# A change to a kernel

A Trainium2 kernel in Tile. Each change is traced through the code before it is run; then its result is given, and at the end why.

## The inputs

From the reference program:

~~~python
D_MODEL = 1024
BATCH = 1
SEQ = 512
DEPTH = 2
HEAD_DIM = 64
N_SLOTS = 8
DILATED_GROUPS = ((128, 1), (512, 4), (2048, 16))
N_GROUPS = len(DILATED_GROUPS)
HALF_SPAN = 64
BLK = 64
ATT_WIDTH = N_SLOTS * HEAD_DIM
QKV_WIDTH = N_GROUPS * 3 * ATT_WIDTH
ALIBI_MAX = 8.0
POOL_WINDOWS = (2, 4, 8, 16)
POOL_GROUP = 128
POOL_WIDTH = len(POOL_WINDOWS) * POOL_GROUP
IN_WIDTH = QKV_WIDTH + POOL_WIDTH + 2 * D_MODEL
D_FF = -(-8 * D_MODEL // (3 * 256)) * 256
ALPHA = (2 * DEPTH) ** 0.25
BETA = (8 * DEPTH) ** -0.25
LN_EPS = 1e-5
N_MOD = 6
kernel_name = "hybrid_dilated_attn_pool_deepnorm_adaln"
_drawn_inputs = setup_inputs
def setup_inputs(seed: int = 0) -> dict:
    key = jax.random.key(seed)
    ks = jax.random.split(key, 20)
    f32 = jnp.float32
    nrm = lambda k, shape, s: jax.random.normal(k, shape, f32) * s
    L = DEPTH
    return {
        "x": nrm(ks[0], (BATCH, SEQ, D_MODEL), 1.0),
        "c": nrm(ks[1], (BATCH, D_MODEL), 1.0),
        "w_ada": nrm(ks[2], (L, D_MODEL, N_MOD * D_MODEL), 0.2 * D_MODEL ** -0.5),
        "b_ada": nrm(ks[3], (L, N_MOD * D_MODEL), 0.01),
        "w_in": nrm(ks[4], (L, D_MODEL, IN_WIDTH), D_MODEL ** -0.5),
        "w_pool_mix": nrm(ks[5], (L, len(POOL_WINDOWS), POOL_GROUP, POOL_GROUP), POOL_GROUP ** -0.5),
        "pool_scale": 1.0 + nrm(ks[6], (L, POOL_WIDTH), 0.1),
        "w_att_out": nrm(ks[7], (L, ATT_WIDTH, D_MODEL), ATT_WIDTH ** -0.5),
        "w_pool_out": nrm(ks[8], (L, POOL_WIDTH, D_MODEL), POOL_WIDTH ** -0.5),
        "w_o": nrm(ks[9], (L, D_MODEL, D_MODEL), BETA * D_MODEL ** -0.5),
        "ln1_g": 1.0 + nrm(ks[10], (L, D_MODEL), 0.05),
        "ln1_b": nrm(ks[11], (L, D_MODEL), 0.02),
        "w_ffn_in": nrm(ks[12], (L, D_MODEL, 2 * D_FF), D_MODEL ** -0.5),
        "w_ffn_out": nrm(ks[13], (L, D_FF, D_MODEL), BETA * D_FF ** -0.5),
        "ln2_g": 1.0 + nrm(ks[14], (L, D_MODEL), 0.05),
        "ln2_b": nrm(ks[15], (L, D_MODEL), 0.02),
    }
def setup_inputs(seed=0):
    import zlib
    import numpy as np
    out = dict(_drawn_inputs(seed))
    spreads = {}
    factors = {'b_ada': 6.908}
    for name, (base, spread) in spreads.items():
        noise = np.random.default_rng([zlib.crc32(name.encode()), seed]).standard_normal(out[name].shape)
        drawn = base * np.exp(spread * noise) if base else spread * noise
        out[name] = __import__('jax').numpy.asarray(drawn.astype(out[name].dtype))
    for name, factor in factors.items():
        out[name] = (out[name] * factor).astype(out[name].dtype)
    return out
~~~

## The kernel

This version passes the check below. Parts that the changes do not touch are left out, as marked.

~~~python
import math
from contextlib import ExitStack
import numpy as np
import concourse.bacc as bacc
import concourse.bass as bass
import concourse.tile as tile
from concourse import mybir
from concourse._compat import with_exitstack
from concourse.bass_utils import run_bass_kernel_spmd
F32 = mybir.dt.float32
F32R = mybir.dt.float32r
AF = mybir.ActivationFunctionType
ALU = mybir.AluOpType
D = 1024
S = 512
L = 2
HD = 64
NH = 8
NG = 3
RATES = (1, 4, 16)
SPAN = 64
ATT = NH * HD
WINDOWS = (2, 4, 8, 16)
DFF = 2816
P = 128
KD = D // P
KF = DFF // P
NT = S // P
ALPHA = (2 * L) ** 0.25
EPS = 1e-5
NEG = -1e30
NRES = 5
TAIL_MIX = "g0 c0 a1 c0 c0 b1 c1 a2 c0 c0 c1 c0 c1 b2 c2 a3 c1 c1 h c2 h c1 c2 h h b3 c3 h h y c2 c2 c3 c2 c3 y c3 c3 c3"
TAIL_FFN = "g0 h h c0 h g1 c0 h c1 c0 c1 g2 c0 c0 c2 g3 h c0 c1 h h c2 h c1 c1 c3 c1 c2 c3 y y c2 c2 c3 c2 y c3 c3 c3"
TAIL_END = "g0 c0 g1 c0 c1 g2 c1 c2 e3 c2 c3 c3"
NBR = 3
NW = 8
def slope(g, h):
    return 2.0 ** (-8.0 * (8 * g + h + 1) / 24.0)
class Net:
    def __init__(self, ctx, tc, a):
        self.tc = tc
        self.nc = tc.nc
        self.a = a
        pool = lambda name, bufs, **k: ctx.enter_context(tc.tile_pool(name=name, bufs=bufs, **k))
        self.cst = pool("cst", 1)
        self.sb = pool("sb", 1)
        self.ps = pool("ps", 1, space=bass.MemoryType.PSUM)
        self.dr = pool("dr", 1, space=bass.MemoryType.DRAM)
        self.n = 0
# ... lines 51 to 56 left out
    def chunks(self):
        a, out = self.a, []
        res = lambda k: "w" if k < 4 else "g"
        for l in range(L):
            out += [(a["w_in"][l, k], res(k) if l == 0 else res(7 - k), -1) for k in range(KD)]
            out += [(a["w_in"][l, k], "w") for k in range(8, 12)]
            out += [(a["w_in"][l, k], "w") for k in range(36, 40)]
            out += [(a["w_in"][l, k], "w") for k in range(12, 36)]
            for m in range(8):
                if m % 2 == 0:
                    out.append((a["w_pool_out"][l, m // 2], "w"))
                out.append((a["w_in"][l, 48 + m], "w"))
            for m in range(8):
                if m % 2 == 0:
                    out.append((a["w_att_out"][l, m // 2], "w"))
                out.append((a["w_in"][l, 40 + m], "w"))
            out += [(a["w_o"][l, k], "w" if 3 <= k < 7 else "g", 2 * l) for k in range(KD)]
            out += [(a["w_ffn_in"][l, m], "w" if m < 4 or m >= 2 * NBR else "g", -1 if m < 2 * NBR else None) for m in range(2 * KF)]
            out += [(a["w_ffn_out"][l, k], res(k - KF + NRES) if k >= KF - NRES else "w", 2 * l + 1) for k in range(KF)]
        return out
    def prefetch(self, loads, splits, scales=None):
        n = len(self.plan)
        scales = max(splits, scales or splits)
        loads = max(loads, scales)
        info = lambda i: (self.plan[i] + (None,))[2]
        for i in range(min(n, self.pos + loads)):
            if i not in self.raws and i not in self.ready:
                self.raws[i] = self.chunk(self.plan[i][0])
        for i in range(min(n, self.pos + scales)):
            if i in self.raws and i not in self.scaled and info(i) is not None and info(i) >= 0:
                assert not self.ada
                self.scaled.add(i)
                self.nc.gpsimd.tensor_mul(self.raws[i], self.raws[i], self.gate[info(i)][0])
        for i in range(min(n, self.pos + splits)):
            if i not in self.ready:
                raw = self.raws.pop(i)
                if self.plan[i][1] == "w":
                    hi, lo = (self.t("w", [P, D], F32R, NW) for _ in range(2))
                else:
                    hi, lo = self.g([P, D], F32R), self.g([P, D], F32R)
                self.split(hi, lo, raw, info(i) == -1)
                self.ready[i] = (hi, lo)
    def weights(self, loads=7, splits=3):
        self.prefetch(max(loads, 1), max(splits, 1), loads - 1)
        w = self.ready[self.pos]
        self.ready[self.pos] = True
        self.pos += 1
        return w
    def defer(self, n, fn):
        self.later.append([n, fn])
# ... lines 107 to 119 left out
    def drain(self):
        while self.later or self.attn or self.ada:
            self.slot()
    def name(self, s):
        self.n += 1
        return f"{s}_{self.n}"
    def t(self, tag, shape, dt, bufs):
        return self.sb.tile(shape, dt, tag=tag, name=self.name(tag), bufs=bufs)
    def g(self, shape=(P, 2, S), dt=F32):
        return self.t("g", list(shape), dt, 23)
    def bank(self, tag="mm"):
        return self.ps.tile([P, S], F32, tag=tag, name=self.name(tag), bufs={"mm": 4, "s": 2, "pt": 2}[tag])
    def consts(self):
        nc, a = self.nc, self.a
        self.ident = self.cst.tile([P, P], F32, name="ident")
        self.eps = self.cst.tile([P, 1], F32, name="eps")
        self.silc = self.cst.tile([P, D], F32, name="silc")
        self.tab = self.cst.tile([P, 4, 256], F32, name="tab")
        self.qsc = self.cst.tile([P, 8], F32, name="qsc")
        self.edge = self.cst.tile([P, 4, 2, 8], F32, name="edge")
        self.bcol = self.cst.tile([P, L, 48], F32, name="bcol")
        self.pcol = self.cst.tile([P, L, 4], F32, name="pcol")
        self.mod = self.cst.tile([P, L, 48], F32, name="modc")
# ... lines 143 to 145 left out
        nc.gpsimd.dma_start(out=self.ident, in_=a["k_ident"])
        nc.gpsimd.dma_start(out=self.bcol, in_=a["b_col"])
        one = self.cst.tile([1, P], F32, name="one")
        nc.vector.memset(one, 1.0)
        nc.scalar.activation(self.row, self.row, AF.Silu)
        nc.scalar.activation(self.t("nm", [P, 1], F32, 4), self.eps, AF.Sqrt)
        self.sbank = [self.bank() for _ in range(2)]
        for hf in range(2):
            nc.tensor.matmul(self.sbank[hf], lhsT=one, rhs=self.row[:, hf * S : hf * S + S], start=True, stop=True)
        b1 = self.bcol[:, :, 0:32].rearrange("p l (k e) -> p l k e", e=2)[:, :, :, 1]
        for b in (b1, self.bcol[:, :, 32:48]):
            nc.gpsimd.tensor_scalar(b, b, 1.0, None, op0=ALU.add)
    def more_consts(self):
        nc, a = self.nc, self.a
        nc.gpsimd.dma_start(out=self.qsc, in_=a["k_qsc"])
        nc.gpsimd.dma_start(out=self.tab, in_=a["k_tab"])
        nc.gpsimd.dma_start(out=self.edge, in_=a["k_edge"])
        nc.gpsimd.dma_start(out=self.pcol, in_=a["p_col"])
    def chunk(self, src):
        raw = self.t("raw", [P, D], F32, 7)
        self.nc.sync.dma_start(out=raw, in_=src)
        return raw
    def split(self, dst_hi, dst_lo, src, pool=False):
        self.nc.scalar.copy(dst_hi, src)
        (self.nc.gpsimd if pool else self.nc.vector).tensor_sub(dst_lo, src, dst_hi.bitcast(F32))
    def ada_load(self, l, m):
        return self.chunk(self.a["w_ada"][l, m])
    def ada_part(self, l, m, raw):
        self.nc.vector.scalar_tensor_tensor(raw, raw, 1.0, self.silc, op0=ALU.mult, op1=ALU.mult, accum_out=self.mod[:, l, m : m + 1])
    def ada_bias(self, l, m, n):
        c = slice(m, m + n)
        self.nc.vector.tensor_add(self.mod[:, l, c], self.mod[:, l, c], self.bcol[:, l, c])
    def ada_run(self, lc, mc, lg, mg, out):
        nc = self.nc
        cols = [(lc, mc + i) for i in range(16)] if lc < L else []
        jobs = cols + [(lg, mg + i) for i in range(KD)]
        raws = {}
        for i in range(len(jobs) + 1):
            if i < len(jobs):
                raws[i] = self.ada_load(*jobs[i])
            if i >= 1:
                self.ada_part(*jobs[i - 1], raws.pop(i - 1))
            if i and i == len(cols):
                self.ada_bias(lc, mc, 16)
            yield
        self.ada_bias(lg, mg, KD)
        yield
        pt = self.bank("pt")
        nc.tensor.transpose(pt[0:KD, 0:P], self.mod[:, lg, mg : mg + KD], self.ident)
        gr = self.t("gr", [KD, P], F32, 1)
        nc.vector.tensor_copy(gr, pt[0:KD, 0:P])
        d = self.dr.tile([1, D], F32, tag="dg", name=self.name("dg"), bufs=2)
        nc.gpsimd.dma_start(out=d.rearrange("o (k p) -> (o k) p", k=KD), in_=gr)
        row = self.g([P, D])
        nc.gpsimd.dma_start(out=row, in_=d.broadcast_to([P, D]))
        out.append(row)
    def mm3(self, out, whi, wlo, xhi, xlo, first, last):
        mm = self.nc.tensor.matmul
        mm(out, lhsT=whi, rhs=xhi, start=first, stop=False)
        mm(out, lhsT=whi, rhs=xlo, start=False, stop=False)
        mm(out, lhsT=wlo, rhs=xhi, start=False, stop=last)
    def proj(self, out, w, x, ks, woff=0, cols=slice(None)):
        hi, lo = w
        for i, k in enumerate(ks):
            o = woff + i * P
            xk = x(k)
            self.mm3(out[:, cols], hi[:, o : o + P], lo[:, o : o + P], xk[:, 0, cols], xk[:, 1, cols], i == 0, i == len(ks) - 1)
    def rstd(self, ss, n=1):
        nc = self.nc
        r = self.t("rs", [P, n], F32, 4)
        ve = self.t("ve", [P, n], F32, 4)
        tmp = self.t("nt", [P, n], F32, 4)
        nc.scalar.activation(r, ss, AF.Sqrt, bias=self.eps, scale=1.0 / D)
        nc.vector.tensor_scalar(ve, ss, 1.0 / D, EPS, op0=ALU.mult, op1=ALU.add)
        nc.vector.reciprocal(r, r)
        if n == 1:
            nc.vector.scalar_tensor_tensor(tmp, r, ve, r, op0=ALU.mult, op1=ALU.mult)
        else:
            nc.vector.tensor_mul(tmp, r, r)
            nc.vector.tensor_mul(tmp, tmp, ve)
        nc.vector.tensor_scalar(tmp, tmp, -0.5, 1.5, op0=ALU.mult, op1=ALU.add)
        nc.vector.tensor_mul(r, r, tmp)
        return r
    def stats(self, x, sm, junk):
        nc = self.nc
        nm = self.t("nm", [P, 1], F32, 4)
        ss = self.t("ss", [P, 1], F32, 4)
        nc.vector.tensor_scalar(nm, sm, -1.0 / D, None, op0=ALU.mult)
        nc.scalar.activation(junk, x, AF.Square, bias=nm, scale=1.0, accum_out=ss)
        return nm, self.rstd(ss)
    def norm0(self, x, sm):
        nc = self.nc
        hn = self.g([P, D])
        nm, r = self.stats(x, sm, hn)
        nc.vector.tensor_mul(nm, nm, r)
        nc.scalar.activation(hn, x, AF.Identity, bias=nm, scale=r)
        return hn
    def new_h(self):
        self.hA = [self.t("h", [P, 4, 2, S], F32R, 2) for _ in range(2)]
    def h(self, k):
        return self.hA[k // 4][:, k % 4]
    def h_turn(self, hn):
        nc = self.nc
        pbs = []
        for b in range(2):
            pb = self.bank("s")
            for i in range(4):
                k = 4 * b + i
                nc.tensor.transpose(pb[:, i * P : i * P + P], hn[:, k * P : k * P + P], self.ident)
            pbs.append(pb)
        return pbs
    def first_h(self):
        nc = self.nc
        xin = self.a["x"].rearrange("(i r) d -> r i d", r=NT)
        xs = [self.g([P, D]) for _ in range(NT)]
        for t in range(NT):
            nc.sync.dma_start(out=xs[t], in_=xin[t])
        hnT = [self.g([P, 2, S]) for _ in range(4)]
        hs = [self.g([P, D]) for _ in range(NT)]
        self.araw = {}
        self.first_ada(0, 0)
        self.prefetch(1, 0)
        self.first_ada(1, 0)
        nm = self.t("nm4", [P, NT], F32, 1)
        ss = self.t("ss4", [P, NT], F32, 1)
        rs = {}
        def stat(t):
            st = self.t("bst", [P, 2, 6], F32, 2)
            mv = self.t("mv", [P, 2], F32, 2)
            for i in range(2):
                nc.vector.bn_stats(out=st[:, i, :], in_=xs[t][:, i * S : i * S + S])
            nc.vector.bn_aggr(out=mv, in_=st)
            nc.vector.tensor_scalar(nm[:, t : t + 1], mv[:, 0:1], -1.0, None, op0=ALU.mult)
            nc.vector.tensor_scalar(ss[:, t : t + 1], mv[:, 1:2], float(D), None, op0=ALU.mult)
        def stat_act(t):
            sm = self.t("sm", [P, 2], F32, 4)
            nc.scalar.activation(hs[t], xs[t], AF.Identity, accum_out=sm[:, 0:1])
            nc.scalar.activation(nm[:, t : t + 1], sm[:, 0:1], AF.Copy, scale=-1.0 / D)
            nc.scalar.activation(hs[t], xs[t], AF.Square, bias=nm[:, t : t + 1], scale=1.0, accum_out=ss[:, t : t + 1])
        def root(t):
            c = slice(t, t + 2)
            rs[t // 2] = self.rstd(ss[:, c], 2)
        def norm(t, eng):
            r = rs[t // 2][:, t % 2 : t % 2 + 1]
            eng.tensor_scalar(hs[t], xs[t], nm[:, t : t + 1], r, op0=ALU.add, op1=ALU.mult)
        def turn(t, vec):
            for b in range(2):
                pb = self.bank("pt" if b else "s")
                for i in range(4):
                    k = 4 * b + i
                    nc.tensor.transpose(pb[:, i * P : i * P + P], hs[t][:, k * P : k * P + P], self.ident)
                for i in range(2):
                    o = hnT[2 * b + i][:, :, t * P : t * P + P]
                    s = pb[:, i * 2 * P : (i + 1) * 2 * P].rearrange("p (a n) -> p a n", a=2)
                    if (i, b) in vec:
                        nc.vector.tensor_copy(o, s)
                    else:
                        nc.scalar.copy(o, s)
        def silc(hf):
            nc.scalar.copy(self.silc[:, hf * S : hf * S + S], self.sbank[hf])
        stat(0)
        stat(1)
        root(0)
        norm(0, nc.gpsimd)
        norm(1, nc.gpsimd)
        stat_act(2)
        silc(0)
# ... lines 313 to 315 left out
        norm(2, nc.vector)
        norm(3, nc.gpsimd)
        self.ada_part(0, 0, self.araw[0][0])
        turn(0, [])
        turn(1, [])
        self.prefetch(1, 1)
        self.ada_part(0, 1, self.araw[0][1])
        self.ada_bias(0, 0, 2)
        turn(2, [(0, 0), (0, 1)])
        turn(3, [(0, 0), (0, 1)])
        return hnT
    def first_ada(self, k, stage):
        if stage == 0:
            self.araw[k] = [self.ada_load(0, 2 * k + c) for c in range(2)]
        else:
            for c in range(2):
                self.ada_part(0, 2 * k + c, self.araw[k][c])
            self.ada_bias(0, 2 * k, 2)
    def first_h_tile(self, hnT, k):
        nc = self.nc
        hh = self.h(k)
        src = hnT[k // 2][:, k % 2, :]
        nc.vector.tensor_scalar(src, src, self.mod[:, 0, 2 * k + 1 : 2 * k + 2], self.mod[:, 0, 2 * k : 2 * k + 1], op0=ALU.mult, op1=ALU.add)
        self.split(hh[:, 0, :], hh[:, 1, :], src)
    def values(self, l, hnT, pend):
        nc = self.nc
        self.vb = [self.g([P, 2, S]) for _ in range(NT)]
        w, pv = {}, {}
        def part(k, p, g):
            hh, tk, c = self.h(k), slice(p * P, p * P + P), slice(g * S, g * S + S)
            mm = nc.tensor.matmul
            mm(pv[p, g], lhsT=hh[:, 0, tk], rhs=w[k][0][:, c], start=k == 0, stop=False)
            mm(pv[p, g], lhsT=hh[:, 0, tk], rhs=w[k][1][:, c], start=False, stop=False)
            mm(pv[p, g], lhsT=hh[:, 1, tk], rhs=w[k][0][:, c], start=False, stop=k == KD - 1)
        def done(p, g):
            if (p + g) % 2:
                nc.vector.tensor_copy(self.vb[p][:, g, :], pv[p, g])
            else:
                nc.scalar.copy(self.vb[p][:, g, :], pv[p, g])
        if hnT is not None:
            first = [(p, g) for g in range(2) for p in range(NT)][:7]
            for (p, g), tag in zip(first, ["mm"] * 4 + ["s"] * 2 + ["pt"]):
                pv[p, g] = self.bank(tag)
            self.first_h_tile(hnT, 0)
            self.first_ada(1, 1)
            for k in range(KD):
                w[k] = self.weights(2, 2 if k + 1 < KD else 1)
                if k + 2 < KD:
                    self.first_ada(k + 2, 0)
                for i, (p, g) in enumerate(first):
                    part(k, p, g)
                    if i == 0 and k + 1 < KD:
                        self.first_h_tile(hnT, k + 1)
                if k + 2 < KD:
                    self.first_ada(k + 2, 1)
            for p, g in first:
                done(p, g)
            rest = [(3, 1)]
        else:
            for k in range(KD):
                w[k] = self.weights(4, 1)
            rest = [(p, g) for p in range(NT) for g in range(2)]
        for p, g in rest:
            pv[p, g] = self.bank("mm" if hnT is None else "pt")
            for k in range(KD):
                part(k, p, g)
            if (p, g) == (3, 1):
                self.prefetch(4, 2)
            next(pend, None)
            done(p, g)
        self.vs = [self.g([P, 2, S]) for _ in range(3)]
        def shifted(j, vp):
            for b, tag in enumerate(("s", "pt")):
                sh = range(4) if b == 0 else range(4, 5)
                pt = self.bank(tag)
                for i, s in enumerate(sh):
                    nc.tensor.transpose(pt[:, i * P : i * P + P], vp[:, s].rearrange("d p i -> d (p i)"), self.ident)
                for i, s in enumerate(sh):
                    o = self.vs[s // 2][:, s % 2, j * P : j * P + P]
                    if i % 2:
                        nc.scalar.copy(o, pt[:, i * P : i * P + P])
                    else:
                        nc.vector.tensor_copy(o, pt[:, i * P : i * P + P])
        for j in range(4):
            self.slot()
            pb = self.bank()
            self.proj(pb, self.weights(), self.h, range(KD))
            self.defer(2, lambda j=j, vp=self.padded(pb): shifted(j, vp))
    def padded(self, pb):
        nc = self.nc
        vp = self.t("kp", [P, 5, 4, 32], F32, 2)
        src = pb.rearrange("d (p i) -> d p i", p=4)
        nc.gpsimd.memset(vp[:, 0, :, 0:16], 0.0)
        nc.gpsimd.memset(vp[:, 4, :, 16:32], 0.0)
        for p in range(4):
            mid = src[:, p, 16:112].rearrange("d (s i) -> d s i", s=3)
            if p % 2:
                nc.scalar.copy(vp[:, 1:4, p], mid)
            else:
                nc.vector.tensor_copy(vp[:, 1:4, p], mid)
        nc.scalar.copy(vp[:, 0, :, 16:32], src[:, :, 0:16])
        nc.vector.tensor_copy(vp[:, 4, :, 0:16], src[:, :, 112:128])
        return vp
    def qk(self, l, j):
# ... lines 420 to 423 left out
        dst = {"q0": self.t("q0", [P, S], F32, 2), "q1": qk1[:, 0], "k1": qk1[:, 1], "q2": qk2[:, 0], "k2": qk2[:, 1]}
        for i, nm in enumerate(("q0", "k0", "q1", "k1", "q2", "k2")):
            self.slot()
            pb = self.bank()
            self.proj(pb, self.weights(), self.h, range(KD))
            if nm == "k0":
                out[nm] = self.padded(pb)
            else:
                out[nm] = dst[nm]
                if nm[0] == "q":
                    c = j if nm == "q0" else 4 + j
                    o, i = dst[nm], pb
                    if nm == "q0":
                        o = o.rearrange("d (t p i) -> d p t i", t=4, p=4)
                        i = i.rearrange("d (p t i) -> d p t i", p=4, t=4)
                    nc.scalar.activation(o, i, AF.Copy, scale=self.qsc[:, c : c + 1])
                else:
                    nc.vector.tensor_copy(dst[nm], pb)
        return out
    def attention(self, j, x, res):
# ... lines 444 to 476 left out
        def transposes(blk):
            ptr[blk] = self.g([P, 2, S])
            for h in range(2):
                pt = self.bank("pt")
                for ti in range(2):
                    for b in range(2):
                        c = (2 * ti + b) * P
                        nc.tensor.transpose(pt[:, c : c + P], pr[blk][:, h, ti, b * P : b * P + P], self.ident)
                if h:
                    nc.vector.tensor_copy(ptr[blk][:, h], pt)
                else:
                    nc.scalar.copy(ptr[blk][:, h], pt)
        def values(blk):
            s, tt = divmod(blk, 2)
            if tt == 0:
                pvs[s] = self.bank()
            pv = pvs[s]
            for ti in range(2):
                t = 2 * tt + ti
                for b in range(2):
                    for h in range(2):
                        hd = (2 * j + h) * HD
                        c = (2 * ti + b) * P
                        rhs = ptr[blk][:, h, c : c + P]
                        if s == 0:
                            o = pv[64 * h : 64 * h + 64].rearrange("d (p i) -> d p i", p=4)[:, :, 32 * t : 32 * t + 32]
                            rhs = rhs.rearrange("k (p i) -> k p i", p=4)
                            v = self.vs[(t + b) // 2][:, (t + b) % 2, hd : hd + HD]
                        else:
                            o = pv[64 * h : 64 * h + 64, t * P : t * P + P]
                            v = self.vb[t][:, b, hd : hd + HD]
                        nc.tensor.matmul(o, lhsT=v, rhs=rhs, start=b == 0, stop=b == 1)
        def exchange():
            d1 = self.dr.tile([4, 4, 32, 4], F32, tag="d1", name=self.name("d1"), bufs=2)
            sv = sta.rearrange("q t h e -> q t (h e)")
            for p in range(4):
                nc.gpsimd.dma_start(out=d1[p].rearrange("t i e -> i t e"), in_=sv[32 * p : 32 * p + 32])
            nc.gpsimd.dma_start(out=st[:, 0].rearrange("q p h e -> q p (h e)"), in_=d1.rearrange("p t i e -> (t i) p e"))
# ... lines 515 to 529 left out
        def spread():
            pt = self.bank("pt")
            nc.tensor.transpose(pt[0:16, 0:P], wt.rearrange("q s h p -> q (s h p)"), self.ident)
            wr = self.t("wr", [16, P], F32, 2)
            nc.vector.tensor_copy(wr, pt[0:16, 0:P])
            d2 = self.dr.tile([2, 2, S], F32, tag="d2", name=self.name("d2"), bufs=2)
            nc.gpsimd.dma_start(out=d2.rearrange("s h (p i) -> (s h p) i", p=4), in_=wr)
            wb = self.g([P, 2, S])
            for h in range(2):
                nc.gpsimd.dma_start(out=wb[64 * h : 64 * h + 64], in_=d2[:, h][None].broadcast_to([64, 2, S]))
            return wb
        def combine(wb):
            for s in range(2):
                nc.vector.tensor_mul(wb[:, s], pvs[s], wb[:, s])
            nc.vector.tensor_add(wb[:, 0], wb[:, 0], wb[:, 1])
            at = self.g([P, 2, S], F32R)
            self.split(at[:, 0], at[:, 1], wb[:, 0])
            res.append(at)
# ... lines 548 to 565 left out
    def pooling(self, l, res):
        nc = self.nc
        mix = self.t("q0", [P, 4, P], F32, 2)
        nc.gpsimd.dma_start(out=mix, in_=self.a["w_mix"][l])
        mw = self.g([P, 2, 4, P], F32R)
        self.split(mw[:, 0], mw[:, 1], mix)
        def mixed(g, pp):
            pm = self.bank()
            self.mm3(pm, mw[:, 0, g], mw[:, 1, g], pp[:, 0], pp[:, 1], True, True)
            po = self.g([P, 2, S], F32R)
            sc = self.pcol[:, l, g : g + 1]
            nc.scalar.activation(po[:, 0], pm, AF.Copy, scale=sc)
            nc.vector.scalar_tensor_tensor(po[:, 1], pm, sc, po[:, 0].bitcast(F32), op0=ALU.mult, op1=ALU.subtract)
            res.append(po)
        for g, win in enumerate(WINDOWS):
            self.slot()
            pb = self.bank()
            self.proj(pb, self.weights(), self.h, range(KD))
            E = S + 16
            u = self.g([P, D])
            nc.gpsimd.memset(u[:, 0:8], 0.0)
            nc.gpsimd.memset(u[:, 8 + S : E], 0.0)
            nc.vector.tensor_copy(u[:, 8 : 8 + S].rearrange("c (i p) -> c p i", p=4), pb.rearrange("c (p i) -> c p i", p=4))
            cur = self.g([P, D])
            nc.vector.tensor_add(cur[:, 1:E], u[:, 0 : E - 1], u[:, 1:E])
            lo, hi, sft = 1, E, 1
            for i in range(g):
                nb = self.g([P, D])
                lo, hi = lo + sft, hi - sft
                nc.vector.tensor_add(nb[:, lo:hi], cur[:, lo - sft : hi - sft], cur[:, lo + sft : hi + sft])
                cur = nb
                sft *= 2
            for i in range(2):
                o = cur[:, 8:16] if i == 0 else cur[:, S : S + 8]
                nc.vector.tensor_mul(o, o, self.edge[:, g, i])
            v = u[:, 8 : 8 + S]
            nc.vector.scalar_tensor_tensor(v, cur[:, 8 : 8 + S], 1.0 / win, v, op0=ALU.mult, op1=ALU.subtract)
            pp = self.g([P, 2, S], F32R)
            nat = v.rearrange("c (i p) -> c p i", p=4)
            cls = lambda z: z.rearrange("c (p i) -> c p i", p=4)
            nc.scalar.copy(cls(pp[:, 0]), nat)
            nc.vector.tensor_sub(cls(pp[:, 1]), nat, cls(pp[:, 0].bitcast(F32)))
            self.defer(3, lambda g=g, pp=pp: mixed(g, pp))
    def gates(self, l, pooled):
        nc = self.nc
        ty = []
        for m in range(8):
            self.slot()
            if m % 2 == 0:
                wp = self.weights()
                tm = self.g([P, 2, S])
                ty += [tm[:, 0], tm[:, 1]]
            pg = self.bank()
            self.proj(pg, self.weights(), self.h, range(KD))
            nc.scalar.activation(ty[m], pg, AF.Sigmoid)
            py = self.bank()
            self.proj(py, wp, lambda k: pooled[k], range(4), woff=(m % 2) * S)
            nc.vector.tensor_mul(ty[m], ty[m], py)
        return ty
    def merge(self, l, att, ty):
        nc = self.nc
        out = []
        for m in range(8):
            self.slot()
            if m % 2 == 0:
                wa = self.weights()
                sg = self.g([P, 2, S])
            pg = self.bank()
            self.proj(pg, self.weights(), self.h, range(KD))
            s = sg[:, m % 2]
            nc.scalar.activation(s, pg, AF.Sigmoid)
            if m == 7:
                self.prefetch(7, 6)
            py = self.bank()
            self.proj(py, wa, lambda k: att[k], range(4), woff=(m % 2) * S)
            nc.vector.tensor_mul(s, s, py)
            nc.vector.tensor_add(s, s, ty[m])
            mg = self.g([P, 2, S], F32R)
            self.split(mg[:, 0], mg[:, 1], s)
            out.append(mg)
        self.drain()
        return out
    def tail(self, src, nres, rows, xsrc, xdst, nxt, script, hook=None):
        nc = self.nc
        K = len(src)
        tags = ("s", "s", "pt", "pt", "mm", "mm", "mm", "mm")
        acc = [[self.bank(tags[2 * t + hf]) for hf in range(2)] for t in range(NT)]
        def gemm(t, k, w, hfs=(0, 1)):
            hi, lo = w
            tk = slice(t * P, t * P + P)
            mm = nc.tensor.matmul
            for part, ws in ((0, (hi, lo)), (1, (hi,))):
                for wi, wx in enumerate(ws):
                    for hf in hfs:
                        mm(acc[t][hf], lhsT=src[k][:, part, tk], rhs=wx[:, hf * S : hf * S + S],
                               start=k == 0 and part == 0 and wi == 0, stop=k == K - 1 and part == 1)
        for k in range(K - nres):
            w = self.weights()
            for t in range(NT):
                gemm(t, k, w)
        g, b = rows()
        res = {k: self.weights(4, 1) for k in range(K - nres, K)}
        nc.scalar.activation(self.t("nm", [P, 1], F32, 4), self.eps, AF.Sqrt)
        chains = []
        ks = range(K - nres, K)
        for tok in script.split():
            if tok == "y":
                yield
            elif tok == "h":
                hook()
            elif tok[0] == "c":
                next(chains[int(tok[1])], None)
            else:
                t = int(tok[1])
                part = {"g": ks, "e": ks, "a": ks[:2], "b": ks[2:]}[tok[0]]
                if tok[0] != "b":
                    x = self.g([P, D])
                    nc.gpsimd.dma_start(out=x, in_=xsrc(t))
                    chains.append(self.chain(t, acc[t], x, g, b, xdst(t), nxt))
                for hfs in ((0,), (1,)) if tok[0] == "e" else ((0, 1),):
                    for k in part:
                        gemm(t, k, res[k], hfs)
    def chain(self, t, acc, x, g, b, dst, nxt):
        nc = self.nc
        z, hn = self.g([P, D]), self.g([P, D])
        sm = self.t("sm", [P, 2], F32, 4)
        half = [slice(hf * S, hf * S + S) for hf in range(2)]
        for hf, c in enumerate(half):
            nc.vector.scalar_tensor_tensor(z[:, c], x[:, c], ALPHA, acc[hf], op0=ALU.mult, op1=ALU.add, accum_out=sm[:, hf : hf + 1])
        nm = self.t("nm", [P, 1], F32, 4)
        ss = self.t("ss", [P, 1], F32, 4)
        nc.vector.tensor_scalar(nm, sm[:, 0:1], sm[:, 1:2], -1.0 / D, op0=ALU.add, op1=ALU.mult)
        nc.scalar.activation(hn, z, AF.Square, bias=nm, scale=1.0, accum_out=ss)
        nc.vector.scalar_tensor_tensor(x, z, nm, g, op0=ALU.add, op1=ALU.mult)
        yield
        r = self.rstd(ss)
        if nxt is None:
            for c in half:
                nc.vector.scalar_tensor_tensor(z[:, c], x[:, c], r, b[:, c], op0=ALU.mult, op1=ALU.add)
                nc.sync.dma_start(out=dst[:, c], in_=z[:, c])
            return
        sm2 = self.t("sm", [P, 2], F32, 4)
        nc.vector.scalar_tensor_tensor(z, x, r, b, op0=ALU.mult, op1=ALU.add, accum_out=sm2[:, 0:1])
        nc.gpsimd.dma_start(out=dst, in_=z)
        nm = self.t("nm", [P, 1], F32, 4)
        ss = self.t("ss", [P, 1], F32, 4)
        nc.vector.tensor_scalar(nm, sm2[:, 0:1], -1.0 / D, None, op0=ALU.mult)
        nc.scalar.activation(hn, z, AF.Square, bias=nm, scale=1.0, accum_out=ss)
        yield
        r = self.rstd(ss)
        nc.vector.tensor_mul(nm, nm, r)
        nc.scalar.activation(hn, z, AF.Identity, bias=nm, scale=r)
        yield
        pbs = self.h_turn(hn)
        yield
        tmp = [self.t("q0", [P, 4, P], F32, 2) for _ in range(2)]
        l, which = nxt
        for k in range(KD):
            m = 16 * which + 2 * k
            sh, sc = self.mod[:, l, m : m + 1], self.mod[:, l, m + 1 : m + 2]
            i = k % 4
            nc.vector.tensor_scalar(tmp[k // 4][:, i, :], pbs[k // 4][:, i * P : i * P + P], sc, sh, op0=ALU.mult, op1=ALU.add)
        for q in range(2):
            nc.scalar.copy(self.hA[q][:, :, 0, t * P : t * P + P], tmp[q])
        yield
        for q in range(2):
            hh = self.hA[q][:, :, :, t * P : t * P + P]
            nc.vector.tensor_sub(hh[:, :, 1], tmp[q], hh[:, :, 0].bitcast(F32))
    def rows(self, l, i):
        nc = self.nc
        g = self.g([P, D])
        b = self.g([P, D])
        nc.gpsimd.dma_start(out=g, in_=self.a[f"ln{i}_g"][l : l + 1, :].broadcast_to([P, D]))
        nc.gpsimd.dma_start(out=b, in_=self.a[f"ln{i}_b"][l : l + 1, :].broadcast_to([P, D]))
        return g, b
    def ffn_in(self, l, pend, br):
        nc = self.nc
        gt = [None] * KF
        def fin(m, pa, pb):
            tmp = self.g([P, 2, S])
            nc.scalar.activation(tmp[:, 0], pa, AF.Silu)
            nc.vector.tensor_mul(tmp[:, 1], tmp[:, 0], pb)
            gt[m] = self.g([P, 2, S], F32R)
            self.split(gt[m][:, 0], gt[m][:, 1], tmp[:, 1])
        for i in range(2 * NBR):
            self.proj(br[i][1], br[i][0], self.h, range(KD), cols=slice(256, 512))
            if i % 2:
                self.prefetch(4, (i + 1) // 2)
                fin(i // 2, br[i - 1][1], br[i][1])
        for m in range(NBR, KF):
            pq = []
            for i in range(2):
                self.slot()
                pb = self.bank()
                self.proj(pb, self.weights(), self.h, range(KD))
                pq.append(pb)
            fin(m, *pq)
        return gt
    def run(self):
        a = self.a
        self.consts()
        xs = [self.dr.tile([NT, P, D], F32, name=f"xs{i}") for i in range(3)]
        xin = a["x"].rearrange("(i r) d -> r i d", r=NT)
        xout = a["out"].rearrange("(i r) d -> r i d", r=NT)
        xsrc = [lambda t: xin[t]] + [lambda t, s=s: s[t] for s in xs]
        xdst = [lambda t, s=s: s[t] for s in xs] + [lambda t: xout[t]]
        hnT = self.first_h()
        self.new_h()
        pend = iter(())
        for l in range(L):
            self.values(l, hnT if l == 0 else None, pend)
            if l == 0:
                self.more_consts()
            pooled, att = [], []
            self.pooling(l, pooled)
            self.ada.append(self.ada_run(l, 16, l, 32, self.gate[2 * l]))
            for j in range(4):
                x = self.qk(l, j)
                self.attn.append(self.attention(j, x, att))
            ty = self.gates(l, pooled)
            merged = self.merge(l, att, ty)
            self.new_h()
            br = []
            hook = lambda: br.append((self.weights(4, 1), None))
            pend = self.tail(merged, KD, lambda: self.rows(l, 1), xsrc[2 * l], xdst[2 * l], (l, 1), TAIL_MIX, hook)
            next(pend)
            for i in range(2 * NBR):
                w = br[i][0]
                pb = self.bank("mm" if i < 4 else "pt")
                self.proj(pb, w, self.h, range(KD), cols=slice(0, 256))
                br[i : i + 1] = [(w, pb)]
                if i == 0:
                    next(pend)
                if i == 2 * NBR - 2:
                    next(pend, None)
            self.ada.append(self.ada_run(l + 1, 0, l, 40, self.gate[2 * l + 1]))
            gt = self.ffn_in(l, pend, br)
            self.drain()
            if l + 1 < L:
                self.new_h()
            ahead = iter(range(1, 20))
            pend = self.tail(gt, NRES, lambda: self.rows(l, 2), xsrc[2 * l + 1], xdst[2 * l + 1],
                             (l + 1, 0) if l + 1 < L else None, TAIL_FFN if l + 1 < L else TAIL_END,
                             lambda: self.prefetch(4, min(8, next(ahead))))
            next(pend, None)
@with_exitstack
def encoder(ctx: ExitStack, tc: tile.TileContext, a):
    with tc.manual_schedule():
        Net(ctx, tc, a).run()
def constants():
    ident = np.eye(P, dtype=np.float32)
    tab = np.zeros((4, P, 256), np.float32)
    row, col = np.arange(P)[:, None], np.arange(256)[None, :]
    qp, qi = row // 32, row % 32
    kb, kp, ki = col // 128, (col % 128) // 32, col % 32
    for v, t in enumerate((0, 1, 3)):
        qt = 128 * t + 4 * qi + qp
        kt = 128 * t - 64 + 128 * kb + 4 * ki + kp
        d = np.abs(kt - qt)
        ok = (d <= SPAN) & (kt >= 0) & (kt < S)
# ... lines 826 to 835 left out
    t = np.arange(S)
    for g, w in enumerate(WINDOWS):
        cnt = np.clip(t + w // 2, 0, S) - np.clip(t - w // 2, 0, S)
        edge[g, 0], edge[g, 1] = w / cnt[:8], w / cnt[-8:]
# ... lines 840 to 846 left out
def layout(i):
    c = np.ascontiguousarray
    i = {k: np.asarray(v) for k, v in i.items()}
    w_in = i["w_in"]
    tile_m = lambda w: w.reshape(L, KD, P, -1, P).transpose(0, 3, 2, 1, 4).reshape(L, -1, P, D)
    qkv = w_in[:, :, : 9 * ATT].reshape(L, D, NG, 3, 4, P)
    v12 = qkv[:, :, 1:, 2].reshape(L, KD, P, 2 * ATT)
    v0 = tile_m(c(qkv[:, :, 0, 2]).reshape(L, D, ATT))
    qk = tile_m(c(qkv[:, :, :, :2].transpose(0, 1, 4, 2, 3, 5)).reshape(L, D, 24 * P))
    rest = tile_m(w_in[:, :, 9 * ATT :])
    out_w = lambda w: w.reshape(L, 4, P, 4, 2, P).transpose(0, 3, 2, 4, 1, 5).reshape(L, 4, P, D)
    f = i["w_ffn_in"].reshape(L, D, 2, KF, P).transpose(0, 1, 3, 2, 4).reshape(L, D, 2 * DFF)
    ada = i["w_ada"].reshape(L, D, 6, KD, P).transpose(0, 2, 3, 4, 1)
    cols = ada[:, [0, 1, 3, 4]].reshape(L, 2, 2, KD, P, D).transpose(0, 1, 3, 2, 4, 5)
    ada = np.concatenate([cols.reshape(L, 32, P, D), ada[:, [2, 5]].reshape(L, 16, P, D)], axis=1)
    b_ada = i["b_ada"].reshape(L, 6, KD, P)
    b_col = b_ada[:, [0, 1, 3, 4]].reshape(L, 2, 2, KD, P).transpose(0, 1, 3, 2, 4).reshape(L, 32, P)
# ... lines 864 to 883 left out
def kernel(**inputs):
    arrays = layout(inputs)
    nc = bacc.Bacc("TRN2", target_bir_lowering=False, num_devices=1)
    a = {}
    for n, v in arrays.items():
        a[n] = nc.dram_tensor(n, v.shape, mybir.dt.from_np(v.dtype), kind="ExternalInput").ap()
    a["out"] = nc.dram_tensor("out", (S, D), F32, kind="ExternalOutput").ap()
    with tile.TileContext(nc) as tc:
        encoder(tc, a)
    r = run_bass_kernel_spmd(nc, [arrays], core_ids=[0])
    return r.results[0]["out"].reshape(1, S, D)
~~~

## The check

Each version is built for the chip and then run in the instruction-level simulator with its race detector on. The run must end, and the outputs must be finite and agree with the reference within bounds. A version can fail by a data race, a semaphore race, a deadlock, NaN or inf, wrong values, a read of memory that it has not written, or a refusal by the build. The simulator fills memory that was never written with NaN and refuses most reads of bytes that still belong to an earlier tile. Tile gives a tile its slot at its first write; tiles of one tag take their slots in the order in which the code first writes them, while other ready work may be reordered; a deadlock over slots is found when the kernel is built.

## Change 1, to the kernel above

~~~diff
--- before.py
+++ after.py
@@ -30,9 +30,9 @@
 EPS = 1e-5
 NEG = -1e30
 NRES = 5
-TAIL_MIX = "g0 c0 a1 c0 c0 b1 c1 a2 c0 c0 c1 c0 c1 b2 c2 a3 c1 c1 h c2 h c1 c2 h h b3 c3 h h y c2 c2 c3 c2 c3 y c3 c3 c3"
-TAIL_FFN = "g0 h h c0 h g1 c0 h c1 c0 c1 g2 c0 c0 c2 g3 h c0 c1 h h c2 h c1 c1 c3 c1 c2 c3 y y c2 c2 c3 c2 y c3 c3 c3"
-TAIL_END = "g0 c0 g1 c0 c1 g2 c1 c2 e3 c2 c3 c3"
+TAIL_MIX = "g0x8 c0 g1x2 c0 c0 g1x6 c1 g2x2 c0 c0 c0 c1 c0 c0 c1 g2x6 c2 g3x2 c1 c1 c1 h c2 h c1 c1 c2 h h g3x6 c3 h h nx2 c2 c2 c2 c3 c2 c2 c3 nx8 c3 nx2 c3 c3 c3 c3"
+TAIL_FFN = "g0x5 h h c0 h g1x5 c0 h c1 c0 c1 g2x5 c2 g3x3 c0 g3x2 c0 c0 h c0 c0 h h c2 h c1 c1 nx4 c3 c1 c1 c2 c1 c1 c3 nx8 c2 c2 c2 c3 c2 c2 nx4 c3 c3 c3 c3 c3"
+TAIL_END = "g0x5 c0 g1x5 c0 c1 g2x5 c1 c2 e3 c2 c3 c3"
 NBR = 3
 NW = 8
 def slope(g, h):
@@ -204,12 +204,13 @@
         mm(out, lhsT=whi, rhs=xhi, start=first, stop=False)
         mm(out, lhsT=whi, rhs=xlo, start=False, stop=False)
         mm(out, lhsT=wlo, rhs=xhi, start=False, stop=last)
-    def proj(self, out, w, x, ks, woff=0, cols=slice(None)):
+    def proj(self, out, w, x, ks, woff=0, cols=slice(None), ends=None):
         hi, lo = w
-        for i, k in enumerate(ks):
-            o = woff + i * P
+        a, b = ends or (ks[0], ks[-1])
+        for k in ks:
+            o = woff + k * P
             xk = x(k)
-            self.mm3(out[:, cols], hi[:, o : o + P], lo[:, o : o + P], xk[:, 0, cols], xk[:, 1, cols], i == 0, i == len(ks) - 1)
+            self.mm3(out[:, cols], hi[:, o : o + P], lo[:, o : o + P], xk[:, 0, cols], xk[:, 1, cols], k == a, k == b)
     def rstd(self, ss, n=1):
         nc = self.nc
         r = self.t("rs", [P, n], F32, 4)
@@ -337,7 +338,7 @@
         src = hnT[k // 2][:, k % 2, :]
         nc.vector.tensor_scalar(src, src, self.mod[:, 0, 2 * k + 1 : 2 * k + 2], self.mod[:, 0, 2 * k : 2 * k + 1], op0=ALU.mult, op1=ALU.add)
         self.split(hh[:, 0, :], hh[:, 1, :], src)
-    def values(self, l, hnT, pend):
+    def values(self, l, hnT):
         nc = self.nc
         self.vb = [self.g([P, 2, S]) for _ in range(NT)]
         w, pv = {}, {}
@@ -372,16 +373,17 @@
                 done(p, g)
             rest = [(3, 1)]
         else:
-            for k in range(KD):
-                w[k] = self.weights(4, 1)
             rest = [(p, g) for p in range(NT) for g in range(2)]
         for p, g in rest:
             pv[p, g] = self.bank("mm" if hnT is None else "pt")
             for k in range(KD):
+                if k not in w:
+                    w[k] = self.weights(4, 1)
                 part(k, p, g)
+                if hnT is None and k % 4 == 3:
+                    yield
             if (p, g) == (3, 1):
                 self.prefetch(4, 2)
-            next(pend, None)
             done(p, g)
         self.vs = [self.g([P, 2, S]) for _ in range(3)]
         def shifted(j, vp):
@@ -645,7 +647,7 @@
             out.append(mg)
         self.drain()
         return out
-    def tail(self, src, nres, rows, xsrc, xdst, nxt, script, hook=None):
+    def tail(self, src, nres, rows, xsrc, xdst, nxt, script, calls):
         nc = self.nc
         K = len(src)
         tags = ("s", "s", "pt", "pt", "mm", "mm", "mm", "mm")
@@ -666,25 +668,27 @@
         g, b = rows()
         res = {k: self.weights(4, 1) for k in range(K - nres, K)}
         nc.scalar.activation(self.t("nm", [P, 1], F32, 4), self.eps, AF.Sqrt)
-        chains = []
-        ks = range(K - nres, K)
+        chains, at = {}, [K - nres] * NT
         for tok in script.split():
-            if tok == "y":
-                yield
-            elif tok == "h":
-                hook()
-            elif tok[0] == "c":
-                next(chains[int(tok[1])], None)
-            else:
-                t = int(tok[1])
-                part = {"g": ks, "e": ks, "a": ks[:2], "b": ks[2:]}[tok[0]]
-                if tok[0] != "b":
-                    x = self.g([P, D])
-                    nc.gpsimd.dma_start(out=x, in_=xsrc(t))
-                    chains.append(self.chain(t, acc[t], x, g, b, xdst(t), nxt))
-                for hfs in ((0,), (1,)) if tok[0] == "e" else ((0, 1),):
-                    for k in part:
-                        gemm(t, k, res[k], hfs)
+            tok, n = (tok.split("x") + ["1"])[:2]
+            for i in range(int(n)):
+                if tok[0] in calls:
+                    calls[tok[0]]()
+                elif tok[0] == "c":
+                    next(chains[int(tok[1])], None)
+                else:
+                    t = int(tok[1])
+                    if t not in chains:
+                        x = self.g([P, D])
+                        nc.gpsimd.dma_start(out=x, in_=xsrc(t))
+                        chains[t] = self.chain(t, acc[t], x, g, b, xdst(t), nxt)
+                    if tok[0] == "e":
+                        for hf in range(2):
+                            for k in range(K - nres, K):
+                                gemm(t, k, res[k], (hf,))
+                    else:
+                        gemm(t, at[t], res[at[t]])
+                        at[t] += 1
     def chain(self, t, acc, x, g, b, dst, nxt):
         nc = self.nc
         z, hn = self.g([P, D]), self.g([P, D])
@@ -720,17 +724,17 @@
         yield
         tmp = [self.t("q0", [P, 4, P], F32, 2) for _ in range(2)]
         l, which = nxt
-        for k in range(KD):
-            m = 16 * which + 2 * k
-            sh, sc = self.mod[:, l, m : m + 1], self.mod[:, l, m + 1 : m + 2]
-            i = k % 4
-            nc.vector.tensor_scalar(tmp[k // 4][:, i, :], pbs[k // 4][:, i * P : i * P + P], sc, sh, op0=ALU.mult, op1=ALU.add)
         for q in range(2):
+            for i in range(4):
+                m = 16 * which + 8 * q + 2 * i
+                sh, sc = self.mod[:, l, m : m + 1], self.mod[:, l, m + 1 : m + 2]
+                nc.vector.tensor_scalar(tmp[q][:, i, :], pbs[q][:, i * P : i * P + P], sc, sh, op0=ALU.mult, op1=ALU.add)
             nc.scalar.copy(self.hA[q][:, :, 0, t * P : t * P + P], tmp[q])
-        yield
+            yield
         for q in range(2):
             hh = self.hA[q][:, :, :, t * P : t * P + P]
             nc.vector.tensor_sub(hh[:, :, 1], tmp[q], hh[:, :, 0].bitcast(F32))
+            yield
     def rows(self, l, i):
         nc = self.nc
         g = self.g([P, D])
@@ -738,7 +742,7 @@
         nc.gpsimd.dma_start(out=g, in_=self.a[f"ln{i}_g"][l : l + 1, :].broadcast_to([P, D]))
         nc.gpsimd.dma_start(out=b, in_=self.a[f"ln{i}_b"][l : l + 1, :].broadcast_to([P, D]))
         return g, b
-    def ffn_in(self, l, pend, br):
+    def ffn_in(self, l, br):
         nc = self.nc
         gt = [None] * KF
         def fin(m, pa, pb):
@@ -771,11 +775,14 @@
         xdst = [lambda t, s=s: s[t] for s in xs] + [lambda t: xout[t]]
         hnT = self.first_h()
         self.new_h()
-        pend = iter(())
         for l in range(L):
-            self.values(l, hnT if l == 0 else None, pend)
             if l == 0:
+                for _ in self.values(0, hnT):
+                    pass
                 self.more_consts()
+            else:
+                for _ in vals:
+                    pass
             pooled, att = [], []
             self.pooling(l, pooled)
             self.ada.append(self.ada_run(l, 16, l, 32, self.gate[2 * l]))
@@ -786,28 +793,28 @@
             merged = self.merge(l, att, ty)
             self.new_h()
             br = []
-            hook = lambda: br.append((self.weights(4, 1), None))
-            pend = self.tail(merged, KD, lambda: self.rows(l, 1), xsrc[2 * l], xdst[2 * l], (l, 1), TAIL_MIX, hook)
-            next(pend)
-            for i in range(2 * NBR):
-                w = br[i][0]
-                pb = self.bank("mm" if i < 4 else "pt")
-                self.proj(pb, w, self.h, range(KD), cols=slice(0, 256))
-                br[i : i + 1] = [(w, pb)]
-                if i == 0:
-                    next(pend)
-                if i == 2 * NBR - 2:
-                    next(pend, None)
+            def bridge():
+                for i in range(2 * NBR):
+                    pb = self.bank("mm" if i < 4 else "pt")
+                    for ks in (range(4), range(4, 8)):
+                        self.proj(pb, br[i][0], self.h, ks, cols=slice(0, 256), ends=(0, 7))
+                        if ks[-1] == 7:
+                            br[i] = (br[i][0], pb)
+                        yield
+            pre = bridge()
+            calls = {"h": lambda: br.append((self.weights(4, 1), None)), "n": lambda: next(pre)}
+            self.tail(merged, KD, lambda: self.rows(l, 1), xsrc[2 * l], xdst[2 * l], (l, 1), TAIL_MIX, calls)
             self.ada.append(self.ada_run(l + 1, 0, l, 40, self.gate[2 * l + 1]))
-            gt = self.ffn_in(l, pend, br)
+            gt = self.ffn_in(l, br)
             self.drain()
             if l + 1 < L:
                 self.new_h()
             ahead = iter(range(1, 20))
-            pend = self.tail(gt, NRES, lambda: self.rows(l, 2), xsrc[2 * l + 1], xdst[2 * l + 1],
-                             (l + 1, 0) if l + 1 < L else None, TAIL_FFN if l + 1 < L else TAIL_END,
-                             lambda: self.prefetch(4, min(8, next(ahead))))
-            next(pend, None)
+            more = l + 1 < L
+            vals = self.values(l + 1, None) if more else None
+            calls = {"h": lambda: self.prefetch(4, min(8, next(ahead))), "n": lambda: next(vals)}
+            self.tail(gt, NRES, lambda: self.rows(l, 2), xsrc[2 * l + 1], xdst[2 * l + 1],
+                      (l + 1, 0) if more else None, TAIL_FFN if more else TAIL_END, calls)
 @with_exitstack
 def encoder(ctx: ExitStack, tc: tile.TileContext, a):
     with tc.manual_schedule():
~~~

### Trace

1. The diff, hunk by hunk.
 - Scripts: `xN` repeat counts, `n` tokens, and single `g` steps replacing `a`/`b`/`y`.
 - `proj`: `ends`; the column offset now uses `k` rather than the loop index.
 - `values`: becomes a generator, with weights fetched lazily and a yield at `k % 4 == 3`. It touches `mm` banks, tags `w` and `g`, and reads of `self.h`.
 - `tail`: a plain function with `calls`, a dict `chains` and a counter `at`.
 - `chain`: modulation split by `q`, with extra yields (PSUM `s`, tags `q0` and `h`).
 - `ffn_in`: loses `pend`.
 - `run`: `bridge()` and `vals` are driven by `n`.

2. `proj`. Every printed caller passes `range(KD)`, `range(4)` or, from `bridge`, `range(4)` then `range(4, 8)`. For ranges starting at 0, `o = woff + k * P` equals the old offset. For the second bridge half, k=4 gives o=512, which is the matching weight column. With `ends=(0, 7)` start falls only at k=0 and stop only at k=7, so one accumulation group spans both halves. Could another start in that bank clear its bits between the halves? The Trainium skill says a first matmul clears the bits of its whole bank in the quadrants it writes. Each bridge `pb` is its own bank tile, and columns 256:512 are started in `ffn_in` only after columns 0:256 are complete. Clearing bits leaves data, so the finished half survives.

3. `chain` now has eight segments when `nxt` is set: 1 residual and Square; 2 second norm input; 3 Identity; 4 `h_turn`; 5 the high copy for q=0; 6 the high copy for q=1; 7 `tensor_sub` into `[:, :, 1]` for q=0; 8 the same for q=1. Token tile t of `self.hA` is therefore complete only after the eighth `c` of that t. High parts first appear at segments 5 and 6.

4. TAIL_MIX by hand. c0: 1+2+3+2 = 8. c1: 1+1+1+3+2 = 8. c2: 1+1+1+3+2 = 8. c3: 1+1+1+1+4 = 8. Each g totals 8, h is 6, and n is 2+8+2 = 12 = 6 weights x 2 halves. The bridge reads columns 0:256, token tiles 0 and 1. Both chains reach 8 before the first `nx2`, so these reads follow their writes.

5. MIX banks and slots. Does a bridge bank wait on something behind it? i=0 takes `mm` once c2(1) has read acc[2]; i=1 to 3 come after c3(1); i=4 and 5 take `pt`, freed by c1(1). The w tiles for the first four `h` wait for `res[3..6]`, released by `g3x6`. Those PE matmuls need no later ScalarE result, and the c1 transposes come earlier in PE order. For tag g: 8 merged + 8 tiles of w_o + 2 rows + chain tiles peaks at 23 of 23 (at x2 and again at x3), then drops as hn0, hn1 and the g3 operands are freed. No cycle arises.

6. TAIL_FFN `c` and `h` counts. h is 8, as in the old script; the fifth, which first needs a `w` slot for chunk k=4, comes after all five g3 steps, so `res` is free. For tag g at c2(1): 5 gt + 2 res + 2 rows + hn0 + 8 weight tiles + z1, hn1 + x2, z2, hn2 = 23. x3 then waits for c0(4), whose transposes do not need x3. This does not lock.

7. TAIL_FFN `n` tokens. `rest = [(p, g) for p in range(NT) for g in range(2)]` has p outermost, and `if hnT is None and k % 4 == 3: yield` gives two yields per (p, g), four per token tile.
 - `nx4`: trips 1-4 run (0,0) and (0,1). Before it c0 has been called 1+1+1+1+2+2 = 8 times, so tile 0 is complete.
 - `nx8`: trips 5-8 run (1,0) and (1,1); c1 has reached 2+2+2+2 = 8, so tile 1 is complete. Trips 9-12 run (2,0) and (2,1).
 - last `nx4`: trips 13-16 run (3,0) and (3,1).

8. Is tile 2 complete at trip 9? The c2 tokens before `nx8` are the one after `g2x5`, the one after `h h`, and the one between `c1 c1` and `c1 c1`: three. Chain 2 stands after segment 3, Identity. Its `h_turn`, its copies and its subs are the `c2 c2 c2 ... c2 c2` written after `nx8`. Trip 9 nevertheless runs `part(0, 2, 0)` with `tk = slice(256, 384)`, reading `lhsT=hh[:, 0, tk]` from `self.hA[0]`. The only writers of those bytes under this tile are chain 2's segments 5 and 7, later in the code.

9. Could `self.h` refer to an older complete tile? `run` calls `self.new_h()` before this tail when `l + 1 < L`, and chain 0 writes into those new tiles, so trip 9 reads the new tile in columns that nobody has yet written. Could Tile put chain 2's writes ahead of the read? A read with no earlier writer gets no such dependency; the later write instead becomes write-after-read. The slot is one of the two `h` slots, so columns 256:384 still hold the previous `h` tile's bytes, because chains 0 and 1 overwrote only 0:256. The simulator refuses such a read.

10. Same question for tile 3 at trips 13-16. c3 has reached three segments (after the first `nx4`, before `nx8`, and between the c2 groups); the five writing-side calls follow the last `nx4`. This is a second instance of the same fault.

11. Remaining places. `values(0, hnT)` yields nothing and is simply exhausted. For l=1 `for _ in vals` finishes the last `done` and the shifted part. TAIL_END has no `n`, so `calls["n"]` with `vals = None` is never invoked; its e3 path covers both halves over five k. `mm` banks in the FFN tail: (0,0) and (0,1) use acc[2]'s banks, (1,0) and (1,1) use acc[3]'s after c3(1), and `done` frees each earlier bank before its reuse. The `q0` pairs of successive chains do not overlap: each chain's segment 8 precedes the next chain's segment 5.

12. Weighing. Nothing found stops the build. The read of unwritten token columns 256:384 of the new `h` tile is fixed by code order and so occurs on every schedule. It is met at layer 0's FFN tail, before any output exists. Stale finite data would also give wrong values, but the refused read should come first. The forecast is a read of bytes still belonging to an earlier tile.

Verdict before the run: it reads memory that it has not written, or goes out of bounds (chance of passing: 4 in 100).

### Result

The version read memory that it had not written, or went out of bounds.

~~~text
RuntimeError: Attempt to read data for sbuf tensor h_952_5740 (id: 725) accessed memory that's potentially conflicting with
  - h_600_3521 (line 127, id: 435)
~~~

## Trying a fix

Steps 7 to 10 found it: h_952 is likely the new `h` tile of layer 0's FFN tail, h_600 the earlier owner of its slot, both created at line 127. In `TAIL_FFN`, trips 9 to 16 outrun chains 2 and 3; each group of four needs its chain's eight calls first.

~~~diff
--- before.py
+++ after.py
@@ -32,5 +32,5 @@
 NRES = 5
 TAIL_MIX = "g0x8 c0 g1x2 c0 c0 g1x6 c1 g2x2 c0 c0 c0 c1 c0 c0 c1 g2x6 c2 g3x2 c1 c1 c1 h c2 h c1 c1 c2 h h g3x6 c3 h h nx2 c2 c2 c2 c3 c2 c2 c3 nx8 c3 nx2 c3 c3 c3 c3"
-TAIL_FFN = "g0x5 h h c0 h g1x5 c0 h c1 c0 c1 g2x5 c2 g3x3 c0 g3x2 c0 c0 h c0 c0 h h c2 h c1 c1 nx4 c3 c1 c1 c2 c1 c1 c3 nx8 c2 c2 c2 c3 c2 c2 nx4 c3 c3 c3 c3 c3"
+TAIL_FFN = "g0x5 h h c0 h g1x5 c0 h c1 c0 c1 g2x5 c2 g3x3 c0 g3x2 c0 c0 h c0 c0 h h c2 h c1 c1 nx4 c3 c1 c1 c2 c1 c1 c3 nx4 c2 c2 c2 c3 c2 c2 nx4 c3 c3 c3 c3 c3 nx4"
 TAIL_END = "g0x5 c0 g1x5 c0 c1 g2x5 c1 c2 e3 c2 c3 c3"
 NBR = 3
~~~

The 16 trips remain, four per token tile. Chain 2 reaches 3+3+2 = 8 calls before trip 9, and chain 3 reaches 8 before trip 13. Later reads add no tile: eight weight tiles, two rows, at most four `vb` tiles and the open chain tiles stay below 23, and `mm` banks keep their order. The main risk is a second fault in layer 1 that the first one hid, which the counts make unlikely. Chance of passing: 90 in 100.

The patched version passed the check.

The pass confirms the order: `c1`, `c2` and `c3` each reach eight before the `n` group that reads their token tile, and no slot deadlock arose. It was not run on a chip. The patch cures the fault. Eight calls before each group are enough, but not the least: trips 9 and 13 read only k = 0 to 3, which segments 5 and 7 write, so seven calls would serve them, and trips 10 and 14 are the first to need the eighth. The patch gives up running tile 2's products ahead of chain 2's last five calls and tile 3's ahead of chain 3's; both lacked their inputs there. The printed code shows no further place to mend.

## Why change 1 failed

Dependencies follow code order: a write that comes later in the code only waits for the read, so the read gets whatever the slot holds. The rule that most reads of bytes still belonging to an earlier tile are refused comes from the stated check.

Before the change, `values` called `next(pend, None)` after each (p, g). The tail's remaining `c2` and `c3` had all been issued before the first product of token tile 2.

By the code, a chip would multiply stale activations, giving wrong values (not run).

The trace in hindsight. The forecast was right. Steps 7 and 8 decided it: four yields per token tile against three `c2` before `nx8`. One detail of step 8 is off: the bytes `hh[:, 0, tk]` are written by segment 5 alone, since segment 7 writes `hh[:, 1, tk]`, which trip 9 also reads; the conclusion stands. The counts of eight segments per chain, eight calls per chain in both scripts, twelve `n` in `TAIL_MIX` and sixteen in `TAIL_FFN` hold.

Step 10's second instance, tile 3 at trips 13 to 16 after three `c3`, is absent from the patched version, where eight `c3` precede the last `nx4`. Its pass, with this script alone changed, also settles for the check the doubts over `ends`, the bridge banks and the `g` slots. No deciding step rested on left-out lines.

To carry over. When a script interleaves a producer and a consumer generator, count for each consumer step which bytes it reads and whether the producer segments that write them have run by then.
